# A change to a kernel

A Trainium2 kernel in raw Bass. Each change is traced through the code before it is run; then its result is given, and at the end why.

## The inputs

From the reference program:

~~~python
D_MODEL = 1024
BATCH = 1
SEQ = 512
DEPTH = 2
N_A_LAYERS = DEPTH // 2
N_B_LAYERS = DEPTH - N_A_LAYERS
A_HEADS = 16
A_HEAD_DIM = D_MODEL // A_HEADS
A_QKV_WIDTH = 3 * A_HEADS * A_HEAD_DIM
Q_BLOCK = 128
B_GROUPS = ((128, 1), (512, 4), (2048, 16))
B_N_GROUPS = len(B_GROUPS)
B_HEADS_PER_GROUP = 8
B_HEAD_DIM = 64
B_WINDOW_STEPS = 128
B_Q_WIDTH = B_N_GROUPS * B_HEADS_PER_GROUP * B_HEAD_DIM
B_OUT_WIDTH = B_HEADS_PER_GROUP * B_HEAD_DIM
B_KV_WIDTH = 2 * B_Q_WIDTH
ALIBI_TOTAL_HEADS = B_N_GROUPS * B_HEADS_PER_GROUP
D_FF = 2816
CONV_WIDTH = 3
RMS_EPS = 1e-6
CHUNK = 64
N_EVEN = (DEPTH + 1) // 2
N_ODD = DEPTH // 2
EPS = 1e-6
ROPE_THETA = 10000.0
GM_GROUPS = 4
GM_GROUP_DIM = 128
GM_WIDTH = GM_GROUPS * GM_GROUP_DIM
GM_BLOCK = 128
MLA_HEADS = 8
MLA_Q_RANK = 384
MLA_KV_RANK = 256
MLA_NOPE = 64
MLA_ROPE = 32
MLA_V = 64
MLA_QK = MLA_NOPE + MLA_ROPE
ATTN_BLOCK = 128
EVEN_IN = 2 * GM_WIDTH + MLA_Q_RANK + MLA_KV_RANK + MLA_ROPE
RET_HEADS = 4
def setup_inputs(seed=0):
    out = dict(first_inputs(seed))
    for name, value in second_inputs(seed + 1).items():
        if name != "x":
            out[name + "_2"] = value
    return out
def setup_inputs(seed=0):
    import zlib
    import numpy as np
    out = dict(_drawn_inputs(seed))
    spreads = {}
    factors = {'mla_q_a_norm_2': 4.993,
     'mla_kv_a_norm_2': 3.434,
     'mla_q_norm_2': 4.904,
     'mla_k_norm_2': 5.011,
     'gm_v_norm_2': 3.221,
     'gm_b_s_2': 2.843,
     'ret_out_norm_2': 3.09}
    for name, (base, spread) in spreads.items():
        noise = np.random.default_rng([zlib.crc32(name.encode()), seed]).standard_normal(out[name].shape)
        drawn = base * np.exp(spread * noise) if base else spread * noise
        out[name] = __import__('jax').numpy.asarray(drawn.astype(out[name].dtype))
    for name, factor in factors.items():
        out[name] = (out[name] * factor).astype(out[name].dtype)
    return out
~~~

## The kernel

This version passes the check below. Parts that the changes do not touch are left out, as marked.

~~~python
from contextlib import ExitStack
import numpy as np
import concourse.bass as bass
from concourse import mybir
F32 = mybir.dt.float32
F32R = mybir.dt.float32r
BF16 = mybir.dt.bfloat16
U16 = mybir.dt.uint16
ALU = mybir.AluOpType
ACT = mybir.ActivationFunctionType
AX = mybir.AxisListType.X
S = 512
D = 1024
EPS = 1e-6
NEG = -1.0e38
CT = 8
NRAW = 3
NSP = 4
NSQ = 2
# ... lines 20 to 35 left out
        self.first = 0
# ... lines 37 to 39 left out
        self.first = first
# ... lines 41 to 44 left out
        at = first
# ... lines 46 to 81 left out
    at = 0
    for s in out:
        at = s.place(at)
    return {s.key: s for s in out}, at // CT
class Signal:
    def __init__(self, sem, step=1):
        self.sem, self.step, self.n, self.value, self.known = sem, step, 0, {}, False
# ... lines 89 to 103 left out
    def wait_ge(self, sem, value):
        if value > self.met.get(id(sem), 0):
            self.met[id(sem)] = value
            self.e.wait_ge(sem, value)
# ... lines 108 to 112 left out
class Tiles:
    def __init__(self, nc):
        self.nc = nc
    def sb(self, scope, name, shape, dt=F32):
        return scope.enter_context(self.nc.sbuf_tensor("m_" + name, shape, dt))
    def ring(self, scope, name, n, shape, dt=F32):
        return [self.sb(scope, f"{name}{i}", shape, dt) for i in range(n)]
class Job:
    def __init__(self, n, par, h, segs):
        self.n, self.par, self.h, self.segs = n, par, h, segs
        self.width = sum(s["n"] for s in segs)
class Unit:
    def __init__(self, n, p, part, parts, jobs, g=0):
        self.n, self.p, self.part, self.jobs, self.g = n, p, part, jobs, g
        self.first, self.final = part == 0, part == parts - 1
def causal_units(pairs):
    units, nj = [], 0
    for p in range(pairs):
        for part, qbs in enumerate([(0, 1), (2,), (3,)]):
            jobs = []
            for par in range(2):
                segs, c0 = [], 0
# ... lines 135 to 142 left out
def dilated_units():
    units, nj = [], 0
    for p in range(4):
        for g in (1, 2, 0):
            lots = [[(0, 1), (2, 3)], [(0, 1, 2, 3)], [(0, 1, 2, 3)]][g]
            for part, blks in enumerate(lots):
                jobs = []
                for par in range(2):
                    segs, c0 = [], 0
# ... lines 152 to 156 left out
                    jobs.append(Job(nj, par, 2 * p + par, segs))
                    nj += 1
                units.append(Unit(len(units), p, part, len(lots), jobs, g))
    return units
# ... lines 161 to 167 stand in the diff
SUM_BEFORE = dict(zip(_SUMS[1:], _SUMS))
_ROWS = ["mix0", "ffn0", "mix1", "ffn1", "m2_0", "fm", "qa", "kva", "f2_0", "m2_1", ("ret", 0), ("ret", 1), ("ret", 2),
         ("ret", 3), "f2_1"]
ROW_BEFORE = dict(zip(_ROWS[1:], _ROWS))
def build(nc, a):
    ST, NCH = stages()
    ctx = ExitStack()
    with ctx:
        tl = Tiles(nc)
        sb, ring = tl.sb, tl.ring
        def sem(name, step=1):
            s = Signal(ctx.enter_context(nc.semaphore(name)), step)
            signals.append(s)
            return s
        signals = []
        ps = [ctx.enter_context(nc.psum_tensor(f"ps{i}", [128, 512], F32)) for i in range(8)]
        x = sb(ctx, "x", [128, 8, S])
        xs = sb(ctx, "xs", [128, 8, 2, S], F32R)
        raw = ring(ctx, "raw", NRAW, [128, CT * 128])
        wsp = ring(ctx, "wsp", NSP, [128, 2, CT * 128], F32R)
        cf = sb(ctx, "cf", [128, NCOL])
        ident = sb(ctx, "ident", [128, 128])
# ... lines 190 to 194 left out
        sqs = ring(ctx, "sq", NSQ, [128, S])
        qsum = sb(ctx, "qsum", [128, S])
        rcs = ring(ctx, "rcol", 2, [128, 8])
        gfm = sb(ctx, "gfm", [128, 8])
        line = sb(ctx, "line", [128, 24])
        with ExitStack() as c:
# ... lines 201 to 208 left out
            A_P = ring(c, "A_P", 6, [128, S])
            A_PT = ring(c, "A_PT", 4, [128, S])
# ... lines 211 to 220 left out
        with ExitStack() as c:
# ... lines 222 to 227 left out
            with ExitStack() as c2:
                B_k = sb(c2, "B_k", [128, 12, S])
                B_bias = sb(c2, "B_bias", [128, 2, 512])
                B_P = ring(c2, "B_P", 6, [128, S])
                B_PT = ring(c2, "B_PT", 4, [128, S])
                B_st = ring(c2, "B_st", 6, [128, 16])
        B_rows = qsum
        B_share, B_rest = (sqs[i][:, 384:480].rearrange("p (n g h) -> p n g h", n=4, g=3) for i in range(2))
        with ExitStack() as c:
# ... lines 237 to 255 stand in the diff
            with ExitStack() as c2:
                E_P = ring(c2, "E_P", 6, [128, S])
                E_PT = ring(c2, "E_PT", 4, [128, S])
                E_st = ring(c2, "E_st", 6, [128, 16])
        with ExitStack() as c:
# ... lines 261 to 263 left out
            with ExitStack() as c1:
                O_v = sb(c1, "O_v", [128, 4, 2048])
                with ExitStack() as c2:
                    O_cs = sb(c2, "O_cs", [128, 2, S])
                    O_t = ring(c2, "O_t", 4, [128, S])
                O_D = sb(c1, "O_D", [128, 4, S])
                O_at = ring(c1, "O_at", 8, [128, S])
# ... lines 271 to 276 stand in the diff
            if name == "fm":
                return gfm[:, i:i + 1]
            k = COL[name][0] + i
            return cf[p0:p1, k:k + 1]
# ... lines 281 to 284 left out
        bank_of = {}
        def gathers(nm):
            return F_sum if nm == "m2_0" else qsum
        def bank(*key):
            return ps[bank_of.get(key, 0)]
# ... lines 290 to 310 stand in the diff
            taken = {}
            def take(kind, *key):
                ids = dict(main=(0, 1, 2, 3, 4, 5), side=(6, 7), turn=(4, 5), score=(0, 1, 2, 3), out=(6, 7),
                           osc=(0, 1), opv=(2, 3, 4, 5))[kind]
                n = taken[kind] = taken.get(kind, -1) + 1
                bank_of[key] = b = ids[n % len(ids)]
                return b
# ... lines 318 to 324 left out
            def project(s, half, ready, evacuated, hooks={}):
                at = s.first
                for g in s.groups:
                    own = {m: take("main", s.key, m) for m in g}
                    for k in range(s.K):
                        for m in g:
# ... lines 331 to 341 left out
                                ends.append((s.key, "k", k))
                            if ends:
                                i.then_inc(*s_mm(*ends))
# ... lines 345 to 351 stand in the diff
                    for k in range(s.K):
                        w, o = weights(at // CT), at % CT * 128
                        q.wait_ge(*ready(k))
                        for tb in range(4):
                            t = slice(tb, S, 4) if fourths(ci) else slice(128 * tb, 128 * tb + 128)
                            if k == 0:
                                q.wait_ge(*free[own[tb]])
                            i = mm3(ps[own[tb]][:, :], half(k, 0)[:, t], half(k, 1)[:, t], w[:, 0, o:o + 512],
                                    w[:, 1, o:o + 512], k == 0, k == s.K - 1)
                            ends = []
                            if tb == 3 and at % CT == CT - 4:
                                ends.append(("chunk", at // CT))
                            if k == s.K - 1:
                                ends.append((s.key, ci, tb))
                                free[own[tb]] = evacuated(ci, tb)
# ... lines 367 to 372 stand in the diff
                    q.wait_ge(*free[b])
                    free[b] = s_root[nm]
                    q.wait_ge(*s_ones["ones"])
                    q.wait_ge(*summed)
                    for tb in range(4):
                        i = e.matmul(ps[b][:, tb:tb + 1], tile[:, 128 * tb:128 * tb + 128], ones[:, 0:1],
                                     start=True, stop=True)
                    i.then_inc(*s_stat(nm))
# ... lines 381 to 383 left out
            def row(nm):
                def hook():
                    b = take("side", "row", nm)
                    q.wait_ge(*free[b])
                    q.wait_ge(*s_diag[nm])
                    e.matmul(ps[b][:, :], ones[:, :], diag[:, :], start=True, stop=True).then_inc(*s_row(nm))
                    free[b] = s_rowc[nm]
# ... lines 391 to 397 left out
            def attention(pre, units, spec):
# ... lines 399 to 548 left out
            attention("B", B_units, dict(
                P=B_P, PT=B_PT, before=nothing, among=B_among, to=B_tokens, vready=s_aev["bv", 2, 3],
                ready=lambda u, j: [s_ev["bq", B_tile(u)], s_ev["bk", B_tile(u)]],
                q=lambda u, j, s: B_q[64 * j.par:64 * j.par + 64, B_tile(u), 128 * s["qb"]:128 * s["qb"] + 128],
# ... lines 553 to 555 left out
                evacuated=lambda u: (s_bout if u.g else s_ohi)["B", B_tile(u)]))
            project(ST["bout"], xhalf, lambda k: s_xlo["bmix", k], lambda m: s_x["bout", m])
            ffn("f1", "ffn1", after_outproj("ffn1"))
            hooks = {8: [xstat("fm"), xstat("m2_0")], 15: [row("m2_0")], 22: [row("fm")], 31: [xstat("qa", 3)],
# ... lines 560 to 619 stand in the diff
                v=lambda u, j, kb: E_v[:, kb, 64 * j.h:64 * j.h + 64],
                evacuated=lambda u: s_olo["E", u.p]))
            project(ST["eout"], xhalf, lambda k: s_olo["G", k] if k < 4 else s_olo["E", k - 4], lambda m: s_x["eout", m])
# ... lines 623 to 668 left out
        def vector_program(e):
# ... lines 670 to 678 left out
            def over(s, evacuate):
                for c in s.chunks:
                    lo(c + 2)
                    for g in s.ending[c]:
                        evacuate(g)
# ... lines 684 to 733 left out
            def out_projection(s, nm, gain, before):
                half = len(s.chunks) // 2
# ... lines 736 to 751 left out
            def attention(pre, units, spec):
                P, stt = spec["P"], spec["st"]
                def columns(j):
                    ns = len(j.segs)
                    if pre == "B":
                        return spec["keep"](j)
# ... lines 758 to 764 stand in the diff
                                q.wait_ge(*s_prob[pre, j.n - 6])
                            q.wait_ge(*s_turn[pre, j.n - 6])
                        for si, s in enumerate(j.segs):
                            sc = bank(pre, "score", j.n)[:, s["c0"]:s["c0"] + s["n"]]
                            if pre == "B":
                                q.wait_ge(*spec["biased"](u))
                                i = e.tensor_tensor_reduce(
                                    out=P[j.n % 6][:, s["c0"]:s["c0"] + s["n"]], in0=sc, in1=spec["bias"](u, j, s),
# ... lines 773 to 779 stand in the diff
                    if j.n >= 4:
                        q.wait_ge(*s_pv[pre, (j.n - 4) // 2])
                    e.tensor_copy(spec["PT"][j.n % 4][:, 0:j.width],
                                  bank(pre, "turn", j.n)[:, 0:j.width]).then_inc(*s_vpt((pre, j.n)))
                def normalized(u):
                    for j in u.jobs:
                        ns = len(j.segs)
                        q.wait_ge(*s_exp[pre, j.n])
                        e.reciprocal(stt[j.n % 6][:, 12:12 + ns], columns(j)[0]).then_inc(*s_inv((pre, j.n)))
                    for j in u.jobs:
                        ns, p, st = len(j.segs), P[j.n % 6], stt[j.n % 6]
# ... lines 791 to 812 left out
            def nothing(u):
                pass
            def out_split(pre):
                def out(u):
                    p = u.p if pre == "A" else 4 + u.p
                    q.wait_ge(*s_ohi[pre, u.p])
                    e.tensor_tensor(xs[:, p, 1, :], bank(pre, "out", u.n)[:, :], xs[:, p, 0, :].bitcast(F32),
                                    ALU.subtract).then_inc(*s_olo((pre, u.p)))
                return out
            e.memset(ones[:, :], 1.0).then_inc(*s_ones("ones"))
# ... lines 823 to 828 stand in the diff
            lo(1)
            for k in range(2, 8):
                xlo("mix0", k, "mix0")
            lo(2)
            for k in range(1, 8):
                q.wait_ge(*s_psq["mix0", k])
# ... lines 835 to 983 left out
                chained(p, "top", e.tensor_reduce(top, B_nat[:, :, :, 1, h].rearrange("p n g h -> p n h g"), AX, ALU.min))
# ... lines 985 to 1015 left out
                    e.tensor_copy(B_q[:, t, :], bank("B", "out", u.n)[:, :]).then_inc(*s_bout(("B", t)))
# ... lines 1017 to 1072 left out
            def ei(g):
                for m in g:
# ... lines 1075 to 1091 left out
                    elif m == 5:
                        t = E_t[1]
                        q.wait_ge(*s_mm["ei", 5])
                        q.wait_ge(*s_rowc["m2_0"])
                        e.tensor_tensor(E_kpe[64:128, :], bank("ei", 5)[64:128, :], R[64:128, :], ALU.mult).then_inc(*s_ev(("ei", 5)))
                        q.wait_ge(*s_ev["ei", 5])
                        q.wait_ge(*s_step["gcs", 1])
# ... lines 1099 to 1105 stand in the diff
                        e.tensor_tensor(E_kpe[64:96, :], E_kpe[64:96, :], t[64:96, :], ALU.add).then_inc(*s_step(("kpe", 2)))
                    else:
                        t = E_t[m % 2]
                        if m == 6:
                            q.wait_ge(*s_xlo["cs", 4])
                            q.wait_ge(*s_sq["kva", 1])
# ... lines 1112 to 1122 left out
            def group_norm(tb):
# ... lines 1124 to 1130 left out
                e.tensor_tensor(vv, vv, E_gst[:, tb, 8:12].rearrange("p (g o) -> p g o", o=1).broadcast_to([128, 4, 128]),
                                ALU.mult).then_inc(*s_step(("vn", tb)))
            def ek(g):
                m = g[0]
                q.wait_ge(*s_mm["ek", m])
                q.wait_ge(*s_rowc["kva"])
# ... lines 1137 to 1175 stand in the diff
                if g >= 2:
                    q.wait_ge(*s_olo["G", g - 2])
                e.scalar_tensor_tensor(
                    out=t[:, :].rearrange("p (b t) -> p b t", b=4),
                    in0=bank("gate", g)[:, :].rearrange("p (b t) -> p b t", b=4), scalar=col("gmv", g),
                    in1=E_bB[:, g:g + 1, :].broadcast_to([128, 4, 128]), op0=ALU.mult, op1=ALU.add).then_inc(*s_step(("gate", g)))
# ... lines 1182 to 1208 stand in the diff
                for m in g:
                    q.wait_ge(*s_mm["oi", m])
                    q.wait_ge(*s_rowc["m2_1"])
                    e.tensor_tensor(O_qk[:, m, :], bank("oi", m)[:, :], rb("m2_1")[:, :], ALU.mult).then_inc(*s_ev(("oi", m)))
# ... lines 1213 to 1216 left out
                        e.tensor_tensor(x1, x1, O_cs[:, 0, :], ALU.mult).then_inc(*s_step(("cos", m - 1)))
                        e.tensor_tensor(x2, x2, O_cs[:, 0, :], ALU.mult).then_inc(*s_step(("cos", m)))
                        q.wait_ge(*s_step["cos", m - 1])
                        e.tensor_tensor(x1, x1, O_t[i1][:, :], ALU.subtract).then_inc(*s_step(("rot", m - 1)))
                        q.wait_ge(*s_step["cos", m])
                        e.tensor_tensor(x2, x2, O_t[i2][:, :], ALU.add).then_inc(*s_step(("rot", m)))
# ... lines 1223 to 1269 left out
        def scalar_program(e):
# ... lines 1271 to 1280 left out
            def over(s, evacuate):
                for c in s.chunks:
                    hi(c + 3)
                    for g in s.ending[c]:
                        evacuate(g)
            def nothing(g):
                pass
            def xhi(nm, k, gain, ready, unread=None):
                q.wait_ge(*d_cf["cf"])
                q.wait_ge(*ready)
                if unread:
                    q.wait_ge(*unread)
                e.activation(xs[:, k, 0, :], x[:, k, :], ACT.Copy, scale=col(gain, k)).then_inc(*s_xhi((nm, k)))
            def turn_of(nm, k):
# ... lines 1295 to 1301 stand in the diff
                    out = turn_of(nm, k)
                else:
                    out = gathers(nm)
                    if nm in SUM_BEFORE:
                        q.wait_ge(*s_stat[SUM_BEFORE[nm]])
                q.wait_ge(*ready)
                e.activation(out[:, :], of, ACT.Square, scale=scale).then_inc(*s_sq((nm, k)))
# ... lines 1309 to 1312 left out
            def root(nm, dim, rcol):
                q.wait_ge(*s_stat[nm])
                q.wait_ge(*d_cf["cf"])
                e.activation(rcol[:, 4:8], bank("stat", nm)[:, 0:4], ACT.Sqrt, scale=1.0 / dim,
                             bias=col("eps")).then_inc(*s_root(nm))
# ... lines 1318 to 1339 left out
            def out_projection(s, nm):
                half = len(s.chunks) // 2
# ... lines 1342 to 1352 left out
            def attention(pre, units, spec):
                P, PT, stt = spec["P"], spec["PT"], spec["st"]
                def exps(u):
                    for j in u.jobs:
                        ns, p, st = len(j.segs), P[j.n % 6], stt[j.n % 6]
                        total, top = spec["keep"](j) if pre == "B" else (st[:, 8:8 + ns], st[:, 4:4 + ns])
                        q.wait_ge(*s_top[pre, j.n])
                        if j.n >= 6:
                            q.wait_ge(*s_turn[pre, j.n - 6])
# ... lines 1362 to 1369 stand in the diff
                        q.wait_ge(*s_turn[pre, j.n])
                        if j.n >= 4:
                            q.wait_ge(*s_pv[pre, (j.n - 4) // 2])
                        e.activation(PT[j.n % 4][:, 0:j.width], bank(pre, "turn", j.n)[:, 0:j.width],
                                     ACT.Copy).then_inc(*s_pt((pre, j.n)))
                n = len(units)
                for i in range(n + 3):
                    if 2 <= i <= n + 1 and pre == "B":
                        turned(units[i - 2])
                    if i < n:
                        exps(units[i])
                    spec["among"](i)
                    if i >= 3 and units[i - 3].final:
                        q.wait_ge(*s_pv[pre, units[i - 3].n])
                        spec["out"](units[i - 3])
                    if 2 <= i <= n + 1 and pre != "B":
                        turned(units[i - 2])
            def out_split(pre):
                def out(u):
                    p = u.p if pre == "A" else 4 + u.p
                    e.activation(xs[:, p, 0, :], bank(pre, "out", u.n)[:, :], ACT.Copy).then_inc(*s_ohi((pre, u.p)))
                return out
# ... lines 1392 to 1408 left out
            def rows_out(s, dest, scale, ready):
                def evacuate(g):
                    ci = s.groups.index(g)
                    for tb in range(4):
                        q.wait_ge(*s_mm[s.key, ci, tb])
                        q.wait_ge(*ready(ci))
                        e.activation(dest[:, tb, 512 * ci:512 * ci + 512], bank(s.key, ci, tb)[:, :], ACT.Copy,
                                     scale=scale(ci)[:, tb:tb + 1]).then_inc(*s_aev((s.key, ci, tb)))
                return evacuate
# ... lines 1418 to 1523 left out
            def ei(g):
                for m in g:
                    if m < 5:
# ... lines 1527 to 1529 left out
                        e.activation(E_cs[:, m, 0, :], t[:, :], ACT.Copy, scale=col(nm, k)).then_inc(*s_xhi(("cs", m)))
# ... lines 1531 to 1533 left out
                        if m == 3:
                            root("qa", 384, E_rc[0])
                        if m == 4:
# ... lines 1537 to 1543 stand in the diff
                        q.wait_ge(*s_ev["ei", m])
                        e.activation(E_u[:, m - 6, :], E_t[m % 2][:, :], ACT.Gelu_apprx_tanh).then_inc(*s_soft(("u", m - 6)))
                        if m == 6:
                            row("kva", E_rb[1])
            def eg(g):
                for tb in range(4):
                    q.wait_ge(*s_mm["eg", 0, tb])
                    q.wait_ge(*s_col["both"])
                    e.activation(E_v[:, tb, :], bank("eg", 0, tb)[:, :], ACT.Gelu_apprx_tanh,
                                 scale=rc("m2_0")[:, tb:tb + 1]).then_inc(*s_aev(("eg", 0, tb)))
# ... lines 1554 to 1563 stand in the diff
                    if tb >= 2:
                        q.wait_ge(*s_step["gsum", tb - 2])
                    e.activation(E_t[tb % 2][:, :], E_v[:, tb, :], ACT.Square).then_inc(*s_soft(("gsq", tb)))
                    q.wait_ge(*s_step["gsum", tb])
                    e.activation(E_gst[:, tb, 4:8], E_gst[:, tb, 0:4], ACT.Sqrt, scale=1.0 / 128,
# ... lines 1569 to 1592 stand in the diff
            over(ST["oi"], nothing)
            over(ST["ov"], rows_out(ST["ov"], O_v, lambda ci: rc("m2_1"), lambda ci: s_col["m2_1"]))
# ... lines 1595 to 1627 left out
        def gpsimd_program(e):
            q = Queue(e)
            def load(out, src, d, event):
                e.dma_start(out, src).then_inc(*d(event))
# ... lines 1632 to 1648 left out
            e.memset(B_stat[:, :, :, :, :], 0.0).then_inc(*s_zero("B"))
            for u in B_units:
                if u.first and u.g < 2:
                    a0, a1 = (0, 256) if u.g == 0 else (256, 512)
                    if u.p:
                        q.wait_ge(*s_top["B", B_units[u.n - 3].jobs[-1].n])
# ... lines 1655 to 1673 stand in the diff
                x1, x2 = O_qk[:, m - 1, :], O_qk[:, m, :]
                q.wait_ge(*s_ev["oi", m])
                q.wait_ge(*d_ropeo["ropeo"])
                if m >= 4:
                    q.wait_ge(*s_step["rot", m - 4])
                e.tensor_tensor(O_t[(m - 1) % 4][:, :], x2, O_cs[:, 1, :], ALU.mult).then_inc(*s_rot(("sin", m - 1)))
# ... lines 1680 to 1699 left out
            def load(c):
                if c >= NRAW:
                    q.wait_ge(*s_hi[c - NRAW])
                    q.wait_ge(*s_lo[c - NRAW])
                e.dma_start(raw[c % NRAW][:, :], a["w"][c]).then_inc(*d_w[c % NRAW](("w", c)))
# ... lines 1705 to 1725 left out
def host_consts():
# ... lines 1727 to 1737 left out
    sel = np.zeros((128, 16, 128), f)
# ... lines 1739 to 1743 left out
    bias = np.full((128, 8, 512), NEG, f)
    d0 = i[:, None] + 128 - np.arange(256)[None, :]
    d1 = i[:, None] - i[None, :]
    for h in range(8):
        bias[:, h, 0:256] = np.where((d0 >= 0) & (d0 <= 128), -slopes[0, h] * d0.astype(f), NEG)
# ... lines 1749 to 1757 stand in the diff
        return (np.arange(S, dtype=f)[:, None] * inv[None, :]).astype(np.float64).T
    g = angles(16)
    rp = np.zeros((128, S), f)
# ... lines 1761 to 1859 left out
~~~

## The check

Each version is built for the chip and then run in the instruction-level simulator with its race detector on. The run must end, and the outputs must be finite and agree with the reference within bounds. A version can fail by a data race, a semaphore race, a deadlock, NaN or inf, wrong values, a read of memory that it has not written, or a refusal by the build. The simulator fills memory that was never written with NaN and refuses most reads of bytes that still belong to an earlier tile.

## Change 1, to the kernel above

~~~diff
--- before.py
+++ after.py
@@ -161,7 +161,7 @@
 NORMS = {n: i for i, n in enumerate(["mix0", "ffn0", "mix1", "ffn1", "fm", "m2_0", "f2_0", "m2_1", "f2_1"])}
 SQ_ORDER = [(n, k) for n, K in (("ffn0", 8), ("mix1", 8), ("ffn1", 8)) for k in range(1, K)]
 SQ_ORDER += [(n, k) for k in range(1, 8) for n in ("fm", "m2_0")]
-SQ_ORDER += [("qa", 1), ("qa", 2), ("kva", 1)] + [("eq", k) for k in range(8)]
+SQ_ORDER += [("qa", 1), ("qa", 2), ("kva", 1)]
 SQ_ORDER += [(n, k) for n in ("f2_0", "m2_1", "f2_1") for k in range(1, 8)]
 SQ = {key: n for n, key in enumerate(SQ_ORDER)}
 _SUMS = ["mix0", "ffn0", "mix1", "ffn1", "fm", "qa", "kva", "f2_0", "m2_1", "f2_1"]
@@ -237,19 +237,19 @@
             E_q = sb(c, "E_q", [128, 8, S])
             E_k = sb(c, "E_k", [128, 8, S])
             E_v = sb(c, "E_v", [128, 4, 512])
-            E_r3 = sb(c, "E_r3", [128, S], BF16)
-            E_sel = sb(c, "E_sel", [128, 16, 128], BF16)
+            E_nrm = sb(c, "E_nrm", [128, 4, 32])
             with ExitStack() as c2:
                 E_u = sb(c2, "E_u", [128, 4, S])
                 E_wt = sb(c2, "E_wt", [128, 4, 128])
                 E_bB = sb(c2, "E_bB", [128, 4, 128])
-                E_oneh = sb(c2, "E_oneh", [128, 16, 16])
+                E_oneh = sb(c2, "E_oneh", [128, 4, 32])
                 E_rope = sb(c2, "E_rope", [128, S])
                 E_gcs = [sb(c2, "E_gcs", [128, S]), E_rope]
                 E_kpe = sb(c2, "E_kpe", [128, S])
                 E_cs = sb(c2, "E_cs", [128, 5, 2, S], F32R)
                 E_t = ring(c2, "E_t", 2, [128, S])
-                E_sqk = ring(c2, "E_sqk", 2, [128, S])
+                E_rt = ring(c2, "E_rt", 2, [128, S])
+                E_sqk = ring(c2, "E_sqk", 4, [128, S])
                 E_rb = ring(c2, "E_rb", 2, [128, S])
                 E_rc = ring(c2, "E_rc", 2, [128, 8])
                 E_gst = sb(c2, "E_gst", [128, 4, 12])
@@ -271,6 +271,10 @@
                 O_h = ring(c1, "O_h", 2, [128, S])
             O_go = sb(c, "O_go", [128, 8, 2, S], F32R)
             O_u = ring(c, "O_u", 4, [128, S])
+        E_rows = E_kpe[0:64, :]
+        def E_factor(kind, tb, h, n=1):
+            i = 1 if kind == "k" else 3
+            return E_nrm[:, i, :].rearrange("p (t j r) -> p t j r", t=4, j=2)[:, tb:tb + n, h % 2, h // 2]
         first_squares = A_P + A_PT[0:1]
         A_units, B_units, E_units = causal_units(8), dilated_units(), causal_units(4)
         def col(name, i=0, p0=0, p1=128):
@@ -290,21 +294,22 @@
         d_cf, d_id, d_idb, d_mk = (sem(f"d_{n}", 16) for n in ("cf", "id", "idb", "mk"))
         d_x = [sem(f"d_x{i}", 16) for i in range(4)]
         d_w = [sem(f"d_w{i}", 16) for i in range(NRAW)]
-        d_sel, d_selE = (sem(f"d_{n}", 16) for n in ("sel", "selE"))
+        d_sel = sem("d_sel", 16)
         d_bias = [sem(f"d_bias{g}", 16) for g in range(2)]
         d_gmw, d_gmb, d_oneh, d_rope = (sem(f"d_{n}", 16) for n in ("gmw", "gmb", "oneh", "rope"))
         d_ropeo, d_decay, d_out = (sem(f"d_{n}", 16) for n in ("ropeo", "decay", "out"))
         s_mm, s_stat, s_row, s_score, s_turn, s_pv = (sem(f"s_{n}") for n in ("mm", "stat", "row", "score", "turn", "pv"))
         s_sums, s_gate, s_tok, s_stats, s_back, s_spread, s_scale = (
             sem(f"s_{n}") for n in ("sums", "gate", "tok", "stats", "back", "spread", "scale"))
+        s_cols = sem("s_cols")
         s_hi, s_xhi, s_sq, s_root, s_rowc = (sem(f"s_{n}") for n in ("hi", "xhi", "sq", "root", "rowc"))
         s_conv, s_silu, s_ahi, s_aev, s_soft, s_exp, s_pt, s_ohi = (
             sem(f"s_{n}") for n in ("conv", "silu", "ahi", "aev", "soft", "exp", "pt", "ohi"))
         s_lo, s_xlo, s_x, s_col, s_diag = (sem(f"s_{n}") for n in ("lo", "xlo", "x", "col", "diag"))
         s_ev, s_step, s_tap, s_gated, s_alo, s_olo, s_ones, s_acc = (
             sem(f"s_{n}") for n in ("ev", "step", "tap", "gated", "alo", "olo", "ones", "acc"))
-        s_top, s_inv, s_prob, s_vpt, s_bout = (sem(f"s_{n}") for n in ("top", "inv", "prob", "vpt", "bout"))
-        s_psq, s_zero, s_rot, s_hsum, s_kpe = (sem(f"s_{n}") for n in ("psq", "zero", "rot", "hsum", "kpe"))
+        s_top, s_inv, s_prob, s_vpt, s_bout, s_raw = (sem(f"s_{n}") for n in ("top", "inv", "prob", "vpt", "bout", "raw"))
+        s_psq, s_zero, s_rot, s_hsum, s_kpe, s_qrot = (sem(f"s_{n}") for n in ("psq", "zero", "rot", "hsum", "kpe", "qrot"))
         def tensor_program(e):
             q = Queue(e)
             free = [(s_ones.sem, 0)] * 8
@@ -345,7 +350,7 @@
                             at += 1
                             for hook in hooks.get(at - s.first, ()):
                                 hook()
-            def project_rows(s, half, ready, evacuated, fourths=lambda ci: False):
+            def project_rows(s, half, ready, evacuated, fourths=lambda ci: False, hooks={}):
                 at = s.first
                 for ci, g in enumerate(s.groups):
                     own = [take("main", s.key, ci, tb) for tb in range(4)]
@@ -367,6 +372,8 @@
                             if ends:
                                 i.then_inc(*s_mm(*ends))
                         at += 4
+                        for hook in hooks.get(at - s.first, ()):
+                            hook()
             def stat(nm, tile, summed):
                 def hook():
                     b = take("side", "stat", nm)
@@ -560,60 +567,65 @@
                      44: [row("qa")], 46: [xstat("kva", 2)], 62: [row("kva")]}
             project(ST["ei"], xhalf, lambda k: s_xlo["fm", k], lambda m: s_ev["ei", m], hooks)
             project_rows(ST["eg"], xhalf, lambda k: s_xlo["fm", k], lambda ci, tb: s_aev["eg", ci, tb])
-            b = take("side", "sums")
-            counted = {"n": 0}
-            def sums(tile, h, squared):
+            def pair_sums(kind, p):
                 def hook():
-                    n = counted["n"]
-                    counted["n"] += 1
-                    b = bank_of["sums",]
-                    if n == 0:
+                    if p == 0:
+                        b = take("side", "sums", kind)
                         q.wait_ge(*free[b])
                         q.wait_ge(*d_oneh["oneh"])
-                        free[b] = s_soft["norms"]
-                    q.wait_ge(*squared)
-                    e.matmul(ps[b][0:16, :], E_oneh[0:96, h, :], tile[0:96, :], start=n == 0, stop=n == 15,
-                             skip_group_check=True).then_inc(*s_sums(h))
+                        free[b] = s_soft["rows", kind]
+                    q.wait_ge(*s_sq["e" + kind, 2 * p + 1])
+                    for j in range(2):
+                        i = e.matmul(bank("sums", kind)[32 * j:32 * j + 32, :], E_oneh[0:96, p, :],
+                                     E_sqk[(2 * p + j) % 4][0:96, :], start=p == 0, stop=p == 3, skip_group_check=True)
+                    i.then_inc(*s_sums((kind, p)))
                 return hook
-            def ksum(m):
-                return sums(E_sqk[m % 2], 8 + m, s_sq["ek", m])
-            def qsum(m):
-                return sums(sqs[SQ["eq", m] % NSQ], m, s_sq["eq", m])
+            def columns(kind):
+                def hook():
+                    b = take("side", "columns", kind)
+                    q.wait_ge(*free[b])
+                    q.wait_ge(*s_soft["rows", kind])
+                    for tb in range(4):
+                        i = e.transpose(ps[b][:, 64 * tb:64 * tb + 64], E_rows[:, 128 * tb:128 * tb + 128], ident[0:64, 0:64])
+                    i.then_inc(*s_cols(kind))
+                    free[b] = s_root["E", kind]
+                return hook
+            def key_scale(h):
+                def hook():
+                    b = take("main", "scale", h)
+                    q.wait_ge(*free[b])
+                    q.wait_ge(*s_col["E", "k"])
+                    for tb in range(4):
+                        i = e.matmul(ps[b][0:96, 128 * tb:128 * tb + 128], E_factor("k", tb, h).broadcast_to([128, 96]),
+                                     ident[:, :], start=True, stop=True)
+                    i.then_inc(*s_scale(h))
+                    free[b] = s_step["scale", h]
+                return hook
+            def gate(g):
+                def hook():
+                    b = take("main", "gate", g)
+                    q.wait_ge(*free[b])
+                    q.wait_ge(*s_zero["wt"])
+                    for tb in range(4):
+                        q.wait_ge(*s_step["vn", tb])
+                        i = e.matmul(ps[b][:, 128 * tb:128 * tb + 128], E_v[:, tb, 128 * g:128 * g + 128], E_wt[:, g, :],
+                                     start=True, stop=True)
+                    i.then_inc(*s_gate(g))
+                    free[b] = s_step["gate", g]
+                return hook
             project(ST["ek"], lambda k, i: E_cs[:, 3 + k, i, :], lambda k: s_xlo["cs", 3 + k], lambda m: s_ev["ek", m],
-                    {2 * m + 5: [ksum(m)] for m in range(6)})
+                    {8: [pair_sums("k", 0)], 12: [pair_sums("k", 1)], 16: [pair_sums("k", 2)]})
             project(ST["eq"], lambda k, i: E_cs[:, k, i, :], lambda k: s_xlo["cs", k], lambda m: s_ev["eq", m],
-                    {1: [ksum(6)], 3: [ksum(7)], **{3 * m + 6: [qsum(m)] for m in range(7)}})
-            qsum(7)()
-            for g in range(4):
-                b = take("main", "gate", g)
-                q.wait_ge(*free[b])
-                q.wait_ge(*s_zero["wt"])
-                for tb in range(4):
-                    q.wait_ge(*s_step["vn", tb])
-                    i = e.matmul(ps[b][:, 128 * tb:128 * tb + 128], E_v[:, tb, 128 * g:128 * g + 128], E_wt[:, g, :],
-                                 start=True, stop=True)
-                i.then_inc(*s_gate(g))
-                free[b] = s_step["gate", g]
+                    {4: [pair_sums("k", 3)], 7: [columns("k")], 11: [key_scale(0)], 12: [pair_sums("q", 0), key_scale(1)],
+                     13: [gate(0)], 14: [key_scale(2)], 15: [key_scale(3)], 16: [gate(1)], 17: [key_scale(4)],
+                     18: [pair_sums("q", 1), key_scale(5)], 19: [gate(2)], 20: [key_scale(6)], 21: [key_scale(7)],
+                     22: [gate(3)], 23: [pair_sums("q", 2)]})
             project_rows(ST["ev"], lambda k, i: E_cs[:, 3 + k, i, :], lambda k: s_xlo["cs", 3 + k],
-                         lambda ci, tb: s_aev["ev", ci, tb])
-            def E_scale(h):
-                for name in ("q", "k"):
-                    b = take("turn", "scale", name, h)
-                    q.wait_ge(*free[b])
-                    q.wait_ge(*s_step["r3"])
-                    q.wait_ge(*d_selE["sel"])
-                    e.matmul(ps[b][:, :], E_sel[:, h if name == "q" else 8 + h, :], E_r3[:, :], start=True,
-                             stop=True).then_inc(*s_scale((name, h)))
-                    free[b] = s_step["scale", name, h]
-            def E_before(u):
-                if u.part == 2 and u.p < 3:
-                    E_scale(2 * u.p + 2)
-                    E_scale(2 * u.p + 3)
-            E_scale(0)
-            E_scale(1)
+                         lambda ci, tb: s_aev["ev", ci, tb], hooks={4: [pair_sums("q", 3)]})
+            columns("q")()
             attention("E", E_units, dict(
-                P=E_P, PT=E_PT, before=E_before, among=nothing, to=in_order, vready=s_aev["ev", 0, 3],
-                ready=lambda u, j: [s_step["scale", "q", j.h], s_step["scale", "k", j.h]],
+                P=E_P, PT=E_PT, before=nothing, among=nothing, to=in_order, vready=s_aev["ev", 0, 3],
+                ready=lambda u, j: [s_qrot[j.h], s_step["scale", j.h]],
                 q=lambda u, j, s: E_q[0:96, j.h, 128 * s["qb"]:128 * s["qb"] + 128],
                 k=lambda u, j, s: E_k[0:96, j.h, 0:s["n"]],
                 more=lambda j, s: [(s["n"] - 128, 128, identb[:, :], maskb[:, 1, :])],
@@ -758,7 +770,7 @@
                     return stt[j.n % 6][:, 8:8 + ns], stt[j.n % 6][:, 4:4 + ns]
                 def tops(u):
                     for j in u.jobs:
-                        mx = columns(j)[1]
+                        mx = columns(j)[1] if pre != "E" else stt[j.n % 6][:, 0:len(j.segs)]
                         q.wait_ge(*s_score[pre, j.n])
                         if j.n >= 6:
                             if pre != "B":
@@ -773,7 +785,13 @@
                                     scale=-1.0, scalar=3.0e38, op0=ALU.add, op1=ALU.min, accum_out=mx[:, si:si + 1])
                             else:
                                 i = e.reduce_max(mx[:, si:si + 1], sc, AX, negate=True)
-                        i.then_inc(*s_top((pre, j.n)))
+                        i.then_inc(*(s_raw if pre == "E" else s_top)((pre, j.n)))
+                    if pre == "E":
+                        for j in u.jobs:
+                            ns = len(j.segs)
+                            q.wait_ge(*s_raw[pre, j.n])
+                            e.tensor_tensor(stt[j.n % 6][:, 4:4 + ns], stt[j.n % 6][:, 0:ns],
+                                            E_factor("q", j.segs[0]["qb"], j.h, ns), ALU.mult).then_inc(*s_top((pre, j.n)))
                 def turned(u):
                     j = u.jobs[1]
                     q.wait_ge(*s_turn[pre, j.n])
@@ -823,6 +841,7 @@
             q.wait_ge(*d_cf["cf"])
             e.tensor_tensor(gfm[:, :], cf[:, COL["fin"][0]:COL["fin"][0] + 8], cf[:, COL["m2_0"][0]:COL["m2_0"][0] + 8],
                             ALU.mult).then_inc(*s_ones("gfm"))
+            e.tensor_tensor(line[:, 0:1], col("gq1"), col("gk1"), ALU.mult).then_inc(*s_ones("gqk"))
             lo(0)
             xlo("mix0", 0, "mix0")
             xlo("mix0", 1, "mix0")
@@ -1099,7 +1118,7 @@
                         q.wait_ge(*s_sq["kva", 0])
                         q.wait_ge(*s_xlo["cs", 3])
                         e.tensor_tensor(t[64:96, :], E_kpe[96:128, :], E_gcs[1][96:128, :], ALU.mult).then_inc(*s_step(("kpe", 0)))
-                        q.wait_ge(*s_sq["kpe", 1])
+                        q.wait_ge(*s_sq["kpe", 3])
                         q.wait_ge(*s_step["kpe", 0])
                         e.tensor_tensor(E_kpe[64:96, :], E_kpe[64:96, :], E_gcs[1][64:96, :], ALU.mult).then_inc(*s_step(("kpe", 1)))
                         q.wait_ge(*s_step["kpe", 1])
@@ -1137,39 +1156,13 @@
                 e.tensor_tensor(E_k[0:64, m, :], bank("ek", m)[0:64, :], E_rb[1][0:64, :], ALU.mult).then_inc(*s_ev(("ek", m)))
                 if m % 2:
                     group_norm(m // 2)
-            def eq(g):
-                m = g[0]
-                t = E_t[m % 2]
-                q.wait_ge(*s_mm["eq", m])
-                q.wait_ge(*s_rowc["qa"])
-                e.tensor_tensor(E_q[:, m, :], bank("eq", m)[:, :], E_rb[0][:, :], ALU.mult).then_inc(*s_ev(("eq", m)))
-                q.wait_ge(*s_ev["eq", m])
-                if m >= 2:
-                    q.wait_ge(*s_step["eq", m - 2])
-                e.tensor_tensor(t[64:96, :], E_q[96:128, m, :], E_gcs[0][96:128, :], ALU.mult).then_inc(*s_step(("eqt", m)))
-                q.wait_ge(*s_sq["eq", m])
-                e.tensor_tensor(E_q[64:96, m, :], E_q[64:96, m, :], E_gcs[0][64:96, :], ALU.mult).then_inc(*s_step(("eqc", m)))
-                q.wait_ge(*s_step["eqc", m])
-                e.tensor_tensor(E_q[64:96, m, :], E_q[64:96, m, :], t[64:96, :], ALU.add).then_inc(*s_step(("eq", m)))
-            over(ST["ek"], ek)
-            over(ST["eq"], eq)
-            def piece(i, n):
-                i.then_inc(*s_step(("pieces", n)))
-                q.wait_ge(*s_step["pieces", n])
-            m0, m1 = E_t
-            mid = E_kpe[0:16, 0:256].bitcast(BF16)
-            q.wait_ge(*s_soft["norms"])
-            piece(e.reciprocal(m1[0:16, :], m0[0:16, :]), 0)
-            piece(e.tensor_scalar(m1[0:8, :], m1[0:8, :], 96.0 ** -0.5, None, ALU.mult), 1)
-            q.wait_ge(*s_zero["E"])
-            piece(e.tensor_copy(E_r3[0:16, :], m1[0:16, :]), 2)
-            piece(e.tensor_tensor(m0[0:16, :], m1[0:16, :], E_r3[0:16, :], ALU.subtract), 3)
-            piece(e.tensor_copy(mid[0:16, :], m0[0:16, :]), 4)
-            piece(e.tensor_copy(E_r3[32:48, :], mid[0:16, :]), 5)
-            piece(e.tensor_tensor(m0[0:16, :], m0[0:16, :], mid[0:16, :], ALU.subtract), 6)
-            e.tensor_copy(E_r3[64:80, :], m0[0:16, :]).then_inc(*s_step("r3"))
-            q.wait_ge(*s_step["r3"])
-            for g in range(4):
+            def key_scaled(h):
+                q.wait_ge(*s_scale[h])
+                q.wait_ge(*s_kpe[h])
+                q.wait_ge(*s_ones["gqk"])
+                e.scalar_tensor_tensor(out=E_k[0:96, h, :], in0=bank("scale", h)[0:96, :], scalar=line[0:96, 0:1],
+                                       in1=E_k[0:96, h, :], op0=ALU.mult, op1=ALU.mult).then_inc(*s_step(("scale", h)))
+            def gate(g):
                 t = E_t[g % 2]
                 q.wait_ge(*s_gate[g])
                 q.wait_ge(*d_gmb["gmb"])
@@ -1182,27 +1175,41 @@
                 q.wait_ge(*s_step["gate", g])
                 q.wait_ge(*s_soft["u", g])
                 e.tensor_tensor(t[:, :], t[:, :], E_u[:, g, :], ALU.mult).then_inc(*s_step(("gated", g)))
+            def gate_low(g):
                 q.wait_ge(*s_ohi["G", g])
-                e.tensor_tensor(xs[:, g, 1, :], t[:, :], xs[:, g, 0, :].bitcast(F32), ALU.subtract).then_inc(*s_olo(("G", g)))
+                e.tensor_tensor(xs[:, g, 1, :], E_t[g % 2][:, :], xs[:, g, 0, :].bitcast(F32),
+                                ALU.subtract).then_inc(*s_olo(("G", g)))
+            def eq(g):
+                m = g[0]
+                n = m - 3
+                if 0 <= n < 4:
+                    key_scaled(2 * n)
+                q.wait_ge(*s_mm["eq", m])
+                q.wait_ge(*s_rowc["qa"])
+                e.tensor_tensor(E_q[:, m, :], bank("eq", m)[:, :], E_rb[0][:, :], ALU.mult).then_inc(*s_ev(("eq", m)))
+                q.wait_ge(*s_ev["eq", m])
+                if m >= 2:
+                    q.wait_ge(*s_qrot[m - 2])
+                e.tensor_tensor(E_rt[m % 2][64:96, :], E_q[96:128, m, :], E_gcs[0][96:128, :], ALU.mult).then_inc(*s_step(("eqt", m)))
+                if m == 2:
+                    q.wait_ge(*s_root["E", "k"])
+                    e.reciprocal(E_nrm[:, 1, :], E_nrm[:, 0, :]).then_inc(*s_col(("E", "k")))
+                if 0 <= n < 4:
+                    key_scaled(2 * n + 1)
+                if n > 0:
+                    gate_low(n - 1)
+                if 0 <= n < 4:
+                    gate(n)
+            over(ST["ek"], ek)
+            over(ST["eq"], eq)
             over(ST["ev"], lambda g: None)
-            def E_scaled(h):
-                for name, t in (("q", E_q), ("k", E_k)):
-                    q.wait_ge(*s_scale[name, h])
-                    if name == "q":
-                        q.wait_ge(*s_step["eq", h])
-                    else:
-                        q.wait_ge(*s_kpe[h])
-                    e.scalar_tensor_tensor(out=t[0:96, h, :], in0=bank("scale", name, h)[0:96, :],
-                                           scalar=col("gq1" if name == "q" else "gk1", 0, 0, 96), in1=t[0:96, h, :],
-                                           op0=ALU.mult, op1=ALU.mult).then_inc(*s_step(("scale", name, h)))
-            E_scaled(0)
-            E_scaled(1)
-            q.wait_ge(*s_kpe[7])
-            def E_before(u):
-                if u.part == 2 and u.p < 3:
-                    E_scaled(2 * u.p + 2)
-                    E_scaled(2 * u.p + 3)
-            attention("E", E_units, dict(P=E_P, st=E_st, before=E_before, among=nothing, out=out_split("E")))
+            q.wait_ge(*s_root["E", "q"])
+            e.reciprocal(E_nrm[:, 2, :], E_nrm[:, 2, :]).then_inc(*s_step("qinv"))
+            q.wait_ge(*s_step["qinv"])
+            e.tensor_scalar(E_nrm[:, 3, :], E_nrm[:, 2, :], 96.0 ** -0.5, None, ALU.mult).then_inc(*s_col(("E", "q")))
+            q.wait_ge(*s_col["E", "q"])
+            q.wait_ge(*s_qrot[7])
+            attention("E", E_units, dict(P=E_P, st=E_st, before=nothing, among=nothing, out=out_split("E")))
             out_projection(ST["eout"], "f2_0", "f2_0", lambda m: s_x["fin", m])
             ffn_gated(2, "f2", "f2_0", "eout", "m2_1", "m2_1")
             def oi(g):
@@ -1295,7 +1302,7 @@
                 n = SQ[nm, k]
                 if n >= NSQ:
                     before = SQ_ORDER[n - NSQ]
-                    q.wait_ge(*(s_sums[before[1]] if before[0] == "eq" else s_acc[before]))
+                    q.wait_ge(*s_acc[before])
                 return sqs[n % NSQ]
             def square(nm, k, of, ready, scale=1.0):
                 if k:
@@ -1362,8 +1369,9 @@
                         of = p if pre == "B" else bank(pre, "score", j.n)
                         for si, s in enumerate(j.segs):
                             c = slice(s["c0"], s["c0"] + s["n"])
+                            scale = E_factor("q", s["qb"], j.h) if pre == "E" else -1.0 if pre == "B" else 1.0
                             i = e.activation(p[:, c], of[:, c], ACT.Exp, bias=top[:, si:si + 1],
-                                             scale=-1.0 if pre == "B" else 1.0, accum_out=total[:, si:si + 1])
+                                             scale=scale, accum_out=total[:, si:si + 1])
                         i.then_inc(*s_exp((pre, j.n)))
                 def turned(u):
                     for j in u.jobs[:1] if pre == "B" else u.jobs:
@@ -1537,7 +1545,7 @@
                             row("qa", E_rb[0])
                     elif m == 5:
                         q.wait_ge(*s_ev["ei", 5])
-                        for i in range(2):
+                        for i in range(4):
                             e.activation(E_sqk[i][64:96, :], E_kpe[64:96, :], ACT.Square).then_inc(*s_sq(("kpe", i)))
                         root("kva", 256, E_rc[1])
                     else:
@@ -1554,10 +1562,10 @@
             def ek(g):
                 m = g[0]
                 q.wait_ge(*s_ev["ek", m])
-                q.wait_ge(*s_sq["kpe", m % 2])
-                if m >= 2:
-                    q.wait_ge(*s_sums[8 + m - 2])
-                e.activation(E_sqk[m % 2][0:64, :], E_k[0:64, m, :], ACT.Square).then_inc(*s_sq(("ek", m)))
+                q.wait_ge(*s_sq["kpe", m % 4])
+                if m >= 4:
+                    q.wait_ge(*s_sums["k", (m - 4) // 2])
+                e.activation(E_sqk[m % 4][0:64, :], E_k[0:64, m, :], ACT.Square).then_inc(*s_sq(("ek", m)))
                 if m % 2:
                     tb = m // 2
                     q.wait_ge(*s_aev["eg", 0, tb])
@@ -1569,24 +1577,34 @@
                                  bias=col("eps")).then_inc(*s_soft(("groot", tb)))
             def eq(g):
                 m = g[0]
-                out = turn_of("eq", m)
+                q.wait_ge(*(s_sums["k", 2 + m // 2] if m < 4 else s_sums["q", (m - 4) // 2]))
                 q.wait_ge(*s_ev["eq", m])
-                e.activation(out[0:96, :], E_q[0:96, m, :], ACT.Square).then_inc(*s_sq(("eq", m)))
+                e.activation(E_sqk[m % 4][0:96, :], E_q[0:96, m, :], ACT.Square).then_inc(*s_sq(("eq", m)))
+                if m == 0:
+                    rows("k")
+                elif m == 1:
+                    mean_roots("k")
+                elif m >= 4:
+                    q.wait_ge(*s_step["gated", m - 4])
+                    e.activation(xs[:, m - 4, 0, :], E_t[m % 2][:, :], ACT.Copy).then_inc(*s_ohi(("G", m - 4)))
+            def rows(kind):
+                q.wait_ge(*s_sums[kind, 3])
+                if kind == "q":
+                    q.wait_ge(*s_cols["k"])
+                e.activation(E_rows[:, :], bank("sums", kind)[0:64, :], ACT.Copy).then_inc(*s_soft(("rows", kind)))
+            def mean_roots(kind):
+                q.wait_ge(*s_cols[kind])
+                e.activation(E_nrm[:, 0 if kind == "k" else 2, :].rearrange("p (t j r) -> p t j r", t=4, j=2),
+                             bank("columns", kind)[:, 0:256].rearrange("p (t j r) -> p t j r", t=4, j=2)[:, :, :, 0:4],
+                             ACT.Sqrt, scale=1.0 / 96, bias=col("eps")).then_inc(*s_root(("E", kind)))
             over(ST["ei"], ei)
             over(ST["eg"], eg)
             over(ST["ek"], ek)
             over(ST["eq"], eq)
-            q.wait_ge(*s_sums[7])
-            q.wait_ge(*s_step["eq", 6])
-            e.activation(E_t[0][0:16, :], bank("sums")[0:16, :], ACT.Sqrt, scale=1.0 / 96,
-                         bias=col("eps", 0, 0, 16)).then_inc(*s_soft("norms"))
-            for g in range(4):
-                q.wait_ge(*s_step["gated", g])
-                e.activation(xs[:, g, 0, :], E_t[g % 2][:, :], ACT.Copy).then_inc(*s_ohi(("G", g)))
-            def ev(g):
-                q.wait_ge(*s_gate[3])
-                rows_out(ST["ev"], E_v, lambda ci: E_rc[1], lambda ci: s_col["kva"])(g)
-            over(ST["ev"], ev)
+            rows("q")
+            mean_roots("q")
+            over(ST["ev"], rows_out(ST["ev"], E_v, lambda ci: E_rc[1], lambda ci: s_col["kva"]))
+            q.wait_ge(*s_qrot[7])
             attention("E", E_units, dict(P=E_P, PT=E_PT, st=E_st, among=nothing, out=out_split("E")))
             out_projection(ST["eout"], "f2_0")
             ffn_gated(2, "f2", "m2_1", "m2_1")
@@ -1655,19 +1673,23 @@
                     load(B_bias[:, :, a0:a1], a["biasB"][:, 2 * u.p:2 * u.p + 2, a0:a1], d_bias[u.g], ("bias", u.p))
             margins(1, s_mm["bout", 7])
             q.wait_ge(*s_mm["f1.dn1", 7])
-            load(E_sel[:, :, :].bitcast(U16), a["sel"], d_selE, "sel")
             load(E_wt[:, :, :], a["gmw"], d_gmw, "gmw")
             load(E_bB[:, :, :], a["gmb"], d_gmb, "gmb")
             load(E_oneh[:, :, :], a["oneh"], d_oneh, "oneh")
             load(E_rope[:, :], a["ropem"], d_rope, "rope")
-            e.memset(E_r3[:, :], 0.0).then_inc(*s_zero("E"))
-            q.wait_ge(*s_zero["E"])
             q.wait_ge(*d_gmw["gmw"])
             e.memset(E_wt[64:128, :, 0:64], 0.0).then_inc(*s_zero("wt"))
             q.wait_ge(*s_zero["wt"])
             for m in range(8):
                 q.wait_ge(*s_step["kpe", 2])
                 e.tensor_copy(E_k[64:96, m, :], E_kpe[64:96, :]).then_inc(*s_kpe(m))
+            for m in range(8):
+                part = E_q[64:96, m, :]
+                q.wait_ge(*s_step["eqt", m])
+                q.wait_ge(*s_sq["eq", m])
+                e.tensor_tensor(part, part, E_gcs[0][64:96, :], ALU.mult).then_inc(*s_qrot(("cos", m)))
+                q.wait_ge(*s_qrot["cos", m])
+                e.tensor_tensor(part, part, E_rt[m % 2][64:96, :], ALU.add).then_inc(*s_qrot(m))
             q.wait_ge(*s_mm["f2.dn1", 7])
             load(O_cs[:, :, :], a["ropeo"], d_ropeo, "ropeo")
             for m in range(1, 16, 2):
@@ -1749,9 +1771,9 @@
         bias[:, h, 256:384] = np.where(d1 >= 0, -slopes[1, h] * (4 * d1).astype(f), NEG)
         bias[:, h, 384:512] = np.where((d1 >= 0) & (d1 % 4 == 0), -slopes[2, h] * (4 * d1).astype(f), NEG)
     o["biasB"] = bias
-    oneh = np.zeros((128, 16, 16), f)
-    for h in range(16):
-        oneh[:, h, h] = 1.0
+    oneh = np.zeros((128, 4, 32), f)
+    for p in range(4):
+        oneh[:, p, p] = 1.0
     o["oneh"] = oneh
     def angles(half):
         inv = (10000.0 ** (-np.arange(half, dtype=np.float64) / half)).astype(f)
~~~

### Trace

1. Hunks in order.
   - SQ_ORDER loses its eight "eq" entries.
   - E scope: E_r3 and E_sel go. E_nrm [128,4,32], E_rt x2 and two more E_sqk slots arrive, and E_oneh becomes [128,4,32].
   - E_rows aliases E_kpe[0:64], and E_factor indexes E_nrm.
   - Semaphores s_cols, s_raw and s_qrot are new; d_selE goes.
   - Tensor: project_rows gets hooks. pair_sums, columns, key_scale and gate become hooks.
   - Vector: E row maxima are scaled, gqk goes into `line[:, 0:1]`, and key_scaled, gate and gate_low move into eq.
   - Scalar: squares go into E_sqk, rows and mean_roots are new, and Exp takes an AP scale.
   - GpSimd: the q rotation moves here.
   - Host: oneh has a new shape.

2. Sum layout. Pair p multiplies `E_oneh[0:96, p, :]` (column p is one) into partitions 32j..32j+31. Head 2p+j therefore lands in row 32j+p: head 0 in row 0, head 3 in row 33, head 7 in row 35. All 64 rows are written, the others with zeros. The transposes give column 64tb+32j+r, and mean_roots keeps r<4. E_factor reads j=h%2, r=h//2, which agrees for head 7 (1,3). Do the two open groups clear each other's bits? The Trainium skill's PSUM page gives the zero region as bank x quadrant, and these are quadrants 0 and 1. Each has its own start at p=0.

3. Side banks. The takes alternate: sums k on bank a, columns k on b, sums q on a, columns q on b. Sums q waits `s_soft["rows","k"]`; columns q waits `s_root["E","k"]`. No other side take falls inside an open group.

4. E_sqk slots. Key m=4 rewrites slot 0 after `s_sums["k",0]`, and m=7 rewrites slot 3 after ("k",1). q m=0,1 wait ("k",2), whose pair read slots 0,1. m=2,3 wait ("k",3), m=4,5 wait ("q",0), and m=6,7 wait ("q",1). Rows 64:96 are filled in all four slots by `range(4)`, and the vector rewrite of E_kpe waits kpe 3. Closed.

5. Does the main rotation deadlock? Takes in eq: e0 e1 e2 e3 k0 k1 e4 g0 k2 k3 e5 g1 k4 k5 e6 g2 k6 k7 e7 g3, then four for ev. Each waits for the sixth before it.
   - e4 needs ev 0. e5 needs k0 scaled, the first vector act of eq3; k0 is issued at step 11.
   - g1 needs k1, scaled after ev 3 (step 12).
   - k5 (step 18) needs gate 0, which vector does at the end of eq3 from step 13.
   - k7 (21) needs gate 1. Vector reaches it in eq4 after gate_low(0), which waits scalar eq4. That waits sums q0 (step 12), ev 4 and gated 0, all earlier.
   - g3 needs k5 from vector eq5. The ev banks need e6, g2, k6, k7, all finished by vector eq6.

   No cycle.

6. Scalar and weight splitting. Scalar eq0 waits sums k3 (step 4), and eq1 waits columns k (step 7). Both lie in the first chunk of eq if its 24 steps fill three chunks; ei 88, eg 32 and ek 16 steps are multiples of 8. eq4 waits at most step 15, in chunk two. `hi(c + 3)` and `lo(c + 2)` run before each chunk's evacuations, so later weights exist. rows("q") before over(ev) waits pair 3 at ev step 4, whose chunk was split during eq. Vector eq7 needs ohi G3: scalar eq7 waits ev 7 and gated 3, both earlier. Closed.

7. GpSimd rotation. cos m waits `s_step["eqt", m]` (copy of rows 96:128 taken, E_q written) and `s_sq["eq", m]` (unrotated rows squared). The add waits cos. E_rt[m%2] is rewritten only after `s_qrot[m - 2]`. All operands are SBUF starting at partition 64, the same partitions and hence the same Q7 cores. Scores wait `s_qrot[j.h]`.

8. Key scaling. lhsT is a [128,1] factor broadcast to 96 columns against ident, so out[m,n]=factor[n]. The vector op has one PSUM input, one SBUF tensor and a pointer scalar. It waits scale, kpe and gqk. The square's read of E_k and the write by ev reach it through sq, sums, rows, columns, root and col. The gains were applied after rotation before, so one product on the key is equivalent.

9. Softmax. reduce_max with negate gives -max, times a positive query factor; Exp uses the same factor as scale. Segments (0,1) take `E_factor("q",0,h,2)`; blocks 2 and 3 take one column. Partition is the token within block tb, as the transpose gives. Raw maxima sit in st 0:4 and results in 4:8. s_raw is waited before the multiply, and reuse waits prob and turn of j-6. Vector forms row 3 of E_nrm before attention, and s_top carries it to scalar.

10. Scope reuse. From the start of c2: E_u 0-8K, wt 8-10K, bB 10-12K, oneh 12-12.5K, rope, gcs and kpe to 18.5K, then cs. Later E_P takes 0-12K, E_PT 12-20K, E_st from 20K. E_P is first written after s_top, behind vector's gate work. E_PT covers gcs[0], which GpSimd reads; scalar's `q.wait_ge(*s_qrot[7])` covers that. oneh and E_rows end at sums q3 and columns q, both waited by scalar. E_st lies in E_cs[0], last read by eq matmul 7, which vector waited.

11. E_v. The removed `s_gate[3]` wait guarded gate matmuls against ev evacuation. Scalar eq7 waits gated 3, which vector issues after s_gate[3]. xs writes from m=4 follow the eg matmuls through their evacuations. E_t[g%2] equals E_t[m%2] for g=m-4.

12. Left out: other users of `line`, the F_sum placement against the shifted E tiles, and the remaining context tensors. Growth is 4+4+0.5 KiB minus 1+4+0.5, so 3 KiB; the total cannot be formed. E printed comes to about 99 KiB, the big printed context tensors to 98 KiB. That leaves some room below 208 KiB, but an uncertain amount.

13. `SQ` parity: removing eight entries keeps slots, and f2_0's predecessors are ("qa",2) and ("kva",1), both accumulated under s_acc.

14. Weighing: no printed line yields a fault. The riskiest new access is E_PT over the gcs bytes that GpSimd reads, closed by `s_qrot[7]`. Residual risk is `line` being scratch elsewhere, or space. The forecast is a pass.

Verdict before the run: it passes the check (chance of passing: 77 in 100).

### Result

The version passed the check. It also gave the right result on a Trainium2 chip.

## Why change 1 passed

A near version failed with a data race:

~~~text
RaceCondition: Single-core race (core 0)
WRITE(m_E_PT1) without proper synchronization with prior op READ(m_E_gcs) which is Pool instruction #64, but this WRITE is only synchronized with Pool instructions through #61.
Prior Instruction I-20750 :  PL TensorTensor wait:S[s_sq]>=65 out=[dt.float32@m_E_q_set+265728:[[4096, 32], [1, 512]]] in=[dt.float32@m_E_q_set+265728:[[4096, 32], [1, 512]], dt.float32@m_E_gcs_set+32768:[[512, 32], [1, 512]]] op=AluOpType.mult  update:S[s_qrot]++1
[cut]
~~~

From that version to this one:

~~~diff
--- before.py
+++ after.py
@@ -1209,4 +1209,5 @@
             e.tensor_scalar(E_nrm[:, 3, :], E_nrm[:, 2, :], 96.0 ** -0.5, None, ALU.mult).then_inc(*s_col(("E", "q")))
             q.wait_ge(*s_col["E", "q"])
+            q.wait_ge(*s_qrot[7])
             attention("E", E_units, dict(P=E_P, st=E_st, before=nothing, among=nothing, out=out_split("E")))
             out_projection(ST["eout"], "f2_0", "f2_0", lambda m: s_x["fin", m])
@@ -1604,4 +1605,5 @@
             mean_roots("q")
             over(ST["ev"], rows_out(ST["ev"], E_v, lambda ci: E_rc[1], lambda ci: s_col["kva"]))
+            q.wait_ge(*s_qrot[7])
             attention("E", E_units, dict(P=E_P, PT=E_PT, st=E_st, among=nothing, out=out_split("E")))
             out_projection(ST["eout"], "f2_0")
~~~

The weakest place is the move of the query rotation to GpSimd. Its multiply reads `E_gcs[0][64:96, :]`, and the attention tiles reuse those bytes. From the start of the inner scope, `E_gcs[0]` takes bytes 14848 to 16896 and `E_PT1` takes 14336 to 16384, so they overlap.

Without the two added lines, the score matmuls wait, of Pool's rotation, only for `s_qrot[j.h]` of their own head. The vector program waits at most for `s_qrot[m - 2]` with m = 7, which is head 5. Scalar could then fill `E_PT1` for an early head while Pool still rotated the last one.

The message names that pair: WRITE(m_E_PT1) against READ(m_E_gcs) by Pool #64, ordered only through #61. The output offset 265728 is 64 * 4096 + 7 * 512, so #64 is head 7's multiply. Multiply and add alternate, so #61 is head 5's add.

The two versions differ only in `q.wait_ge(*s_qrot[7])`, added before attention on Vector and on Scalar. Scalar's copy directly orders its `PT` writes. The old kernel rotated on Vector, and the scores waited for scale steps issued after all of that work. The rule is the checker's, taken from the message: a write to reused bytes needs proper synchronization with the old reader.

The trace in hindsight. The forecast was right. Step 10 decided it: it found `E_PT` over the bytes of `E_gcs[0]` and closed that with scalar's `q.wait_ge(*s_qrot[7])`, the same pair as the near version's message. Step 6 has one false number, "ei 88": `E_u[:, m - 6, :]` with four slots gives m = 0 to 9, ten values of 8 steps each, so 80. That is still a multiple of 8, so its conclusion stands. Its chunk alignment also rests on the left-out placement code. Step 12 rested on left-out lines for `line`, the placement of `F_sum` and the space total. The pass settles that the build had room and that no such clash was reported on this run. The chip also gave the right result.

To carry over. When work moves to another engine and its operands lie under tiles of a later scope, compute the byte overlap and check that the later writer waits for the last trip of the moved loop, since a per-head wait covers the loop only up to its own head.
